# A change to a kernel

A Trainium2 kernel in Tile. Each change is traced through the code before it is run; then its result is given, and at the end why.

## The inputs

From the reference program:

~~~python
D_MODEL = 1024
BATCH = 1
SEQ = 256
DEPTH = 1
HEAD_DIM = 64
N_HEADS_A = 8
DILATED_PATTERNS = ((128, 1), (512, 4), (2048, 16))
N_HEADS_B = 4
DIFF_V_DIM = 2 * HEAD_DIM
WIDTH_A = N_HEADS_A * HEAD_DIM
WIDTH_B = N_HEADS_B * DIFF_V_DIM
N_ALIBI_HEADS = N_HEADS_A + N_HEADS_B
ALIBI_IDX_A = (0, 1, 3, 4, 6, 7, 9, 10)
ALIBI_IDX_B = (2, 5, 8, 11)
IN_SIZES = (WIDTH_A, WIDTH_A, WIDTH_A,
            N_HEADS_B * 2 * HEAD_DIM, N_HEADS_B * 2 * HEAD_DIM, WIDTH_B,
            D_MODEL, D_MODEL)
IN_TOTAL = sum(IN_SIZES)
Q_BLOCK = 128
MASK_VALUE = -1e30
N_EXPERTS = 32
TOP_K = 4
D_EXPERT = D_MODEL
SWIGLU_ALPHA = 1.702
SWIGLU_LIMIT = 7.0
MOE_BLOCK = 256
LN_EPS = 1e-5
SUBLN_EPS = 1e-5
DEEPNORM_ALPHA = (2.0 * DEPTH) ** 0.25
DEEPNORM_BETA = (8.0 * DEPTH) ** -0.25
kernel_name = "hybrid_dilated_diffattn_moe_encoder"
_drawn_inputs = setup_inputs
def setup_inputs(seed: int = 0) -> dict:
    key = jax.random.key(seed)
    ks = jax.random.split(key, 24)
    f32 = jnp.float32
    def nrm(k, shape, scale):
        return jax.random.normal(k, shape, f32) * scale
    col_scale = np.ones((IN_TOTAL,), np.float32)
    offs = np.concatenate([[0], np.cumsum(IN_SIZES)])
    col_scale[offs[2]:offs[3]] = DEEPNORM_BETA
    col_scale[offs[5]:offs[6]] = DEEPNORM_BETA
    return {
        "x": jax.random.normal(ks[0], (BATCH, SEQ, D_MODEL), f32),
        "w_in": nrm(ks[1], (DEPTH, D_MODEL, IN_TOTAL), D_MODEL ** -0.5) * jnp.asarray(col_scale),
        "b_in": nrm(ks[2], (DEPTH, IN_TOTAL), 0.01),
        "lambda_q1": nrm(ks[3], (DEPTH, HEAD_DIM), 0.1),
        "lambda_k1": nrm(ks[4], (DEPTH, HEAD_DIM), 0.1),
        "lambda_q2": nrm(ks[5], (DEPTH, HEAD_DIM), 0.1),
        "lambda_k2": nrm(ks[6], (DEPTH, HEAD_DIM), 0.1),
        "subln_g": 1.0 + nrm(ks[7], (DEPTH, DIFF_V_DIM), 0.02),
        "w_proj_a": nrm(ks[8], (DEPTH, WIDTH_A, D_MODEL), WIDTH_A ** -0.5),
        "w_proj_b": nrm(ks[9], (DEPTH, WIDTH_B, D_MODEL), WIDTH_B ** -0.5),
        "w_out": nrm(ks[10], (DEPTH, D_MODEL, D_MODEL), D_MODEL ** -0.5 * DEEPNORM_BETA),
        "b_out": nrm(ks[11], (DEPTH, D_MODEL), 0.01),
        "ln1_g": 1.0 + nrm(ks[12], (DEPTH, D_MODEL), 0.02),
        "ln1_b": nrm(ks[13], (DEPTH, D_MODEL), 0.02),
        "w_router": nrm(ks[14], (DEPTH, D_MODEL, N_EXPERTS), D_MODEL ** -0.5),
        "b_router": nrm(ks[15], (DEPTH, N_EXPERTS), 0.01),
        "w_up": nrm(ks[16], (DEPTH, N_EXPERTS, D_MODEL, 2 * D_EXPERT), D_MODEL ** -0.5),
        "b_up": nrm(ks[17], (DEPTH, N_EXPERTS, 2 * D_EXPERT), 0.01),
        "w_down": nrm(ks[18], (DEPTH, N_EXPERTS, D_EXPERT, D_MODEL), D_EXPERT ** -0.5 * DEEPNORM_BETA),
        "b_down": nrm(ks[19], (DEPTH, N_EXPERTS, D_MODEL), 0.01),
        "ln2_g": 1.0 + nrm(ks[20], (DEPTH, D_MODEL), 0.02),
        "ln2_b": nrm(ks[21], (DEPTH, D_MODEL), 0.02),
    }
def setup_inputs(seed=0):
    import zlib
    import numpy as np
    out = dict(_drawn_inputs(seed))
    spreads = {}
    factors = {'lambda_q1': 4.454,
     'lambda_k1': 3.542,
     'lambda_q2': 41.794,
     'subln_g': 6.367,
     'b_out': 4.079,
     'b_router': 4.124,
     'b_up': 8.0,
     'b_down': 8.0,
     'ln2_g': 8.695,
     'ln2_b': 8.113}
    for name, (base, spread) in spreads.items():
        noise = np.random.default_rng([zlib.crc32(name.encode()), seed]).standard_normal(out[name].shape)
        drawn = base * np.exp(spread * noise) if base else spread * noise
        out[name] = __import__('jax').numpy.asarray(drawn.astype(out[name].dtype))
    for name, factor in factors.items():
        out[name] = (out[name] * factor).astype(out[name].dtype)
    return out
~~~

## The kernel

This version passes the check below. Parts that the changes do not touch are left out, as marked.

~~~python
import math
from contextlib import ExitStack
import numpy as np
import concourse.bass as bass
import concourse.tile as tile
from concourse import mybir
from concourse._compat import with_exitstack
F32 = mybir.dt.float32
F32R = mybir.dt.float32r
BF16 = mybir.dt.bfloat16
I32 = mybir.dt.int32
AF = mybir.ActivationFunctionType
ALU = mybir.AluOpType
PSUM = bass.MemoryType.PSUM
DRAM = bass.MemoryType.DRAM
P = 128
D = 1024
T = 256
NT = T // P
KD = D // P
NE = 32
TOPK = 4
CAP = 64
HD = 64
FE = 1024
ALPHA = 2.0 ** 0.25
LAM0 = 0.8 - 0.6 * math.exp(0.0)
EPS = 1e-5
LIMIT = 7.0
SWA = 1.702
BIG = 3.0e38
SLOPES = (2.0 ** (-8.0 * np.arange(1, 13) / 12.0)).astype(np.float32)
IDX_A = (0, 1, 3, 4, 6, 7, 9, 10)
IDX_B = (2, 5, 8, 11)
C_ID, C_TRI, C_IO, C_DIST, C_NLC = 0, 128, 256, 384, 896
C_SEL = 1408
C_ALL = 1440
def constants():
    c = np.zeros((P, C_ALL), np.float32)
    p = np.arange(P)
    c[:, C_ID:C_ID + P] = np.eye(P)
    c[:, C_TRI:C_TRI + P] = (p[:, None] < p[None, :])
    c[:, C_IO:C_IO + P] = (p % CAP + 1)[None, :]
    c[:, C_SEL:] = (p[:, None] % NE == np.arange(NE)[None, :])
    t = np.arange(T)
    d = np.abs(t[:, None] - t[None, :])
    n = (d <= 64).astype(int) + (d % 4 == 0) + (d % 16 == 0)
    nlc = np.where(n > 0, -np.log(np.maximum(n, 1)), 1e30)
    for tt in range(NT):
        c[:, C_DIST + tt * T:C_DIST + (tt + 1) * T] = d[tt * P:(tt + 1) * P]
        c[:, C_NLC + tt * T:C_NLC + (tt + 1) * T] = nlc[tt * P:(tt + 1) * P]
    return c
def bcast(ap, n, inner):
    return bass.AP(tensor=ap.tensor, offset=ap.offset, ap=[[0, n], [1, inner]])
@with_exitstack
def encoder(ctx, tc, x, xt, w_mix, b_in, lam, b_out, ln1b, cols, b_r, w_ex, b_up, b_dn,
            cst, out):
    nc = tc.nc
    V, S, G, PE = nc.vector, nc.scalar, nc.gpsimd, nc.tensor
    big = ctx.enter_context(tc.tile_pool(name="big", bufs=1))
    const = ctx.enter_context(tc.tile_pool(name="const", bufs=1))
    small = ctx.enter_context(tc.tile_pool(name="small", bufs=2))
    moe = ctx.enter_context(tc.tile_pool(name="moe", bufs=1))
    SLOTS = ("a0", "a1", "a2", "qa", "qb", "tab", "v", "pt", "p", "gbc", "oa", "ob", "ga", "bup", "gb", "s1", "s2", "s0", "w0", "w1",
             "x0", "x1")
    def slot(n, dt=F32):
        return big.tile([P, 2048], dt, name=f"r_{n}", tag=f"r_{n}")
    def part(t, lo, n, a):
        return t[:, lo:lo + n].rearrange("p (a b) -> p a b", a=a)
    ident = const.tile([P, P], F32, name="ident")
    io1 = const.tile([P, P], F32, name="io1")
    ones = const.tile([P, P], F32, name="ones")
    V.memset(ones, 1.0)
    epsc = const.tile([P, 1], F32, name="epsc")
    V.memset(epsc, EPS)
    sel = const.tile([P, NE], BF16, name="sel")
    bupp = const.tile([P, 2 * FE], BF16, name="bupp")
    x1 = const.tile([P, NT, D], F32, name="x1")
    posm = const.tile([P, NT, NE], F32, name="posm")
    gat = const.tile([P, NT, NE], F32, name="gat")
    gatT = const.tile([NE + 1, NT, P], F32, name="gatT")
    cnti = const.tile([P, NE + 1], I32, name="cnti")
    here = {}
    stream = [("g", 0), ("u", 0)]
    for e in range(NE):
        stream += [(("g", e + 1), ("d", e), ("u", e + 1)), (("d", e),)][e == NE - 1]
    stream = [(b, e, m) for b, e in stream for m in range(4)]
    LAST = [SLOTS[(stream.index(("u", NE - 2, 0)) + i) % len(SLOTS)] for i in range(2)]
    def load():
        n = len(here)
        b, e, m = stream[n]
        r = slot(SLOTS[n % len(SLOTS)])
        here[b, e, m] = part(r, 0, 2048, 2)
        c = 1024 if n == len(stream) - 1 else 2048
        for i in range(0, 2048, c):
            nc.sync.dma_start(r[:, i:i + c], w_ex[e, 4 * "gud".index(b) + m, :, i:i + c])
    def weights(b, e):
        while (b, e, 3) not in here:
            load()
        return lambda k: here[b, e, k // 2][:, k % 2]
    with ExitStack() as c1:
        c1.enter_context(tc.manual_schedule())
        psm = c1.enter_context(tc.tile_pool(name="psm", bufs=4, space=PSUM))
        pss = c1.enter_context(tc.tile_pool(name="pss", bufs=1, space=PSUM))
        pst = c1.enter_context(tc.tile_pool(name="pst", bufs=2, space=PSUM))
        xraw = x1.rearrange("p a (c t) -> p (a c) t", t=T)
        xtv = xt.rearrange("(k p) t -> p k t", p=P)
        sl = [slot(n) for n in ("s0", "s1", "s2")]
        slabs = {}
        def load_slab(n, c=2048):
            slabs[n] = sl[n % 3]
            for i in range(0, 2048, c):
                nc.sync.dma_start(slabs[n][:, i:i + c], w_mix[n, :, i:i + c])
        slabs[0] = sl[0]
        for k in range(0, 4, 2):
            nc.sync.dma_start(xraw[:, k:k + 2], xtv[:, k:k + 2])
            nc.sync.dma_start(slabs[0][:, k * 512:(k + 2) * 512], w_mix[0, :, k * 512:(k + 2) * 512])
        nc.sync.dma_start(xraw[:, 4:], xtv[:, 4:])
        bcol = const.tile([P, 73], F32, name="bcol")
        S.dma_start(bcol, cols[:, 0:73])
        load_slab(1)
        v = part(slot("v"), 0, 2048, NT)
        tb = slot("tab")
        dist, nlc, vbc = (part(tb, a, b, NT) for a, b in ((0, 512), (512, 512), (1024, 1024)))
        nc.sync.dma_start(vbc[:, 0], bcast(b_in[1024:1536], P, 512))
        load_slab(2)
        xs2 = [part(slot(n, F32R), 0, 2048, 4) for n in ("x0", "x1")]
        xhl = [xs2[k // 4][:, k % 4] for k in range(KD)]
        nbq = const.tile([P, 41], F32, name="nbq")
        V.tensor_scalar(nbq, bcol[:, :41], -0.125, None, op0=ALU.mult)
        g08 = const.tile([P, 1], F32, name="g08")
        V.tensor_scalar(g08, bcol[:, 40:41], 1.0 - LAM0, None, op0=ALU.mult)
        ws = [slot("w0", F32R), slot("w1", F32R)]
        pieces_in = {}
        def split(n):
            m, i = n // 4, n % 4
            src = slabs[m][:, i * 512:(i + 1) * 512]
            w = ws[n // 2 % 2][:, n % 2 * 1024:n % 2 * 1024 + 1024]
            h, l = w[:, :512], w[:, 512:]
            if m in (2, 3, 8, 9):
                S.activation(h, src, AF.Copy, scale=-0.125)
                V.scalar_tensor_tensor(l, src, -0.125, h.bitcast(F32), op0=ALU.mult, op1=ALU.subtract)
            else:
                S.copy(h, src)
                (G if i == 3 and m or i == 1 and 0 < m < 18 else V).tensor_sub(l, src, h.bitcast(F32))
            pieces_in[n] = w
            if i == 3 and m + 3 < 28:
                load_slab(m + 3)
        hooks = {}
        def at(n, f, *a):
            hooks.setdefault(n, []).append((f, a))
        def next_piece(n):
            if n + 3 < 28 * 4:
                split(n + 3)
            for f, a in hooks.pop(n - 1, ()):
                f(*a)
            return pieces_in.pop(n)
        def products_f(os, n):
            for i in range(4):
                w = next_piece(n + i)
                for j in range(2):
                    for a in range(2):
                        x2 = xhl[2 * i + a]
                        h, l = (w[:, b + a * 256 + j * P:b + a * 256 + (j + 1) * P] for b in (0, 512))
                        if i == 3 and a == 1:
                            PE.matmul(os[j][:, :T], l, x2[:, :T], start=False, stop=False)
                            PE.matmul(os[j], h, x2, start=False, stop=True)
                        else:
                            PE.matmul(os[j], h, x2, start=i == 0 and a == 0, stop=False)
                            PE.matmul(os[j][:, :T], l, x2[:, :T], start=False, stop=False)
        def products_t(os, n, data, ks, last):
            for i, k in enumerate(ks):
                w = next_piece(n + i)
                for tt in range(NT):
                    h, l = data(k, tt)
                    PE.matmul(os[tt], h, w[:, :512], start=k == 0, stop=False)
                    PE.matmul(os[tt], h, w[:, 512:], start=False, stop=False)
                    PE.matmul(os[tt], l, w[:, :512], start=False, stop=k == last)
        def products_q(o, w, i, tt):
            for a in range(2):
                k = 2 * i + a
                (h, l), wh, wl = merged(k, tt), w[:, a * 256:(a + 1) * 256], w[:, 512 + a * 256:512 + (a + 1) * 256]
                PE.matmul(o, h, wh, start=k == 0, stop=False)
                PE.matmul(o, h, wl, start=False, stop=False)
                PE.matmul(o, l, wh, start=False, stop=k == KD - 1)
        def banks():
            return [psm.tile([P, 512], F32, name="pt", tag="mm") for _ in range(2)]
        qk = [part(slot(n), 0, 2048, 8) for n in ("qa", "qb")]
        gates = [part(slot(n), 0, 2048, NT) for n in ("ga", "gb")]
        gbc = slot("gbc")
        def x_of(k, tt):
            return xhl[k][:, tt * P:(tt + 1) * P], xhl[k][:, T + tt * P:T + (tt + 1) * P]
        def unit(n):
            b, c, u = n // 6, n // 2 % 3, n % 2
            pt = banks()
            if n >= 12 or c == 0:
                products_t(pt, 4 * n, x_of, range(KD), KD - 1)
            else:
                products_f(pt, 4 * n)
            for i in range(2):
# ... lines 201 to 206 left out
                elif c == 0:
                    V.tensor_add(v[:, i, b * 512:b * 512 + 512], pt[i], vbc[:, b])
                else:
                    f = 12 * b + 4 * (c - 1) + 2 * u + i
                    o = qk[b][:, 4 * (c - 1) + 2 * u + i]
                    S.activation(o, pt[i][:, :T], AF.Identity, bias=(bcol if c == 2 else nbq)[:, f:f + 1], scale=1.0)
                    V.tensor_add(o, pt[i][:, T:], o)
        rp, rt = slot("p"), slot("pt")
        ps_ = [part(rp, i * 512, 512, NT) for i in range(4)]
        pTs = [part(rt, i * 512, 512, NT) for i in range(2)]
        tabs_ = [part(rt, 1024 + i * 512, 512, NT) for i in range(2)]
        count = {}
        def turn(name, ts):
            count[name] = count.get(name, -1) + 1
            return ts[count[name] % len(ts)]
        oT = [part(slot(n, F32R), 0, 2048, 8) for n in ("oa", "ob")]
        ob = moe.tile([P, 4, T], F32, name="ob", tag="xe1")
        def table(head, masked):
            t = turn("tab", tabs_)
            if masked:
                S.activation(t, dist, AF.Copy, scale=float(SLOPES[head]))
                G.tensor_add(t, t, nlc)
            else:
                S.activation(t, dist, AF.Copy, scale=float(SLOPES[head]))
            return t
        def softmaxes(b, c, tabs):
            sc = pss.tile([P, 2, NT, T], F32, name="sc")
            for tt in range(NT):
                for j in range(2):
                    js = slice(j * HD, (j + 1) * HD)
                    PE.matmul(sc[:, j, tt], qk[b][js, c, tt * P:(tt + 1) * P], qk[b][js, 4 + c], start=True, stop=True)
            nm = small.tile([P, 4], F32, name="nm")
            z = small.tile([P, 4], F32, name="z")
            ps = []
            for j in range(2):
                p = turn("p", ps_)
                for tt in range(NT):
                    i = 2 * j + tt
                    s = moe.tile([P, T], F32, name="s", tag=("gc", "sg", "at", "y2")[i])
# ... lines 246 to 249 left out
            rz = small.tile([P, 4], F32, name="rz")
# ... lines 251 to 253 left out
        def transposed(p, e):
            tp = pst.tile([P, NT, T], F32, name="pt", tag="tp")
            for st in range(NT):
                for tt in range(NT):
                    PE.transpose(tp[:, st, tt * P:(tt + 1) * P], p[:, tt, st * P:(st + 1) * P], ident)
            t = turn("pT", pTs)
            (S.copy if e is S else V.tensor_copy)(t, tp)
            return t
        def scaled_a(hp):
            ps, rz = held[0, hp]
            for j in range(2):
                V.tensor_scalar(ps[j][:, 0], ps[j][:, 0], rz[:, 2 * j:2 * j + 1], None, op0=ALU.mult)
                S.activation(ps[j][:, 1], ps[j][:, 1], AF.Copy, scale=rz[:, 2 * j + 1:2 * j + 2])
        def turned_a(hp):
            held[0, hp] = [transposed(p, e) for p, e in zip(held[0, hp][0], (S, V))]
        def values_a(hp):
            pts = held.pop((0, hp))
            pv = psm.tile([P, 512], F32, name="pv", tag="mm")[:, :T]
            for st in range(NT):
                for j in range(2):
                    c = (2 * hp + j) * HD
                    PE.matmul(pv[j * HD:(j + 1) * HD], v[:, st, c:c + HD], pts[j][:, st], start=st == 0,
                              stop=st == NT - 1)
            S.copy(oT[0][:, hp], pv)
            V.tensor_sub(oT[0][:, 4 + hp], pv, oT[0][:, hp].bitcast(F32))
        def scaled_b(h):
            (p1, p2), rz = held[1, h]
            nl2 = small.tile([P, 2], F32, name="nl2")
            V.tensor_scalar(nl2, rz[:, 2:4], nlam, None, op0=ALU.mult)
            for tt in range(NT):
                S.activation(p2[:, tt], p2[:, tt], AF.Copy, scale=nl2[:, tt:tt + 1])
                V.scalar_tensor_tensor(p1[:, tt], p1[:, tt], rz[:, tt:tt + 1], p2[:, tt], op0=ALU.mult, op1=ALU.add)
        def turned_b(h):
            held[1, h] = transposed(held[1, h][0][0], S)
        def values_b(h):
            dT = held.pop((1, h))
            pv = psm.tile([P, 512], F32, name="pv", tag="mm")[:, :T]
            c = 512 + h * P
            for st in range(NT):
                PE.matmul(pv, v[:, st, c:c + P], dT[:, st], start=st == 0, stop=st == NT - 1)
            S.copy(ob[:, h], pv)
        def squares_b():
            sq = part(rp, 0, 1024, 4)
            ms = pst.tile([P, 512], F32, name="pt", tag="tp")
            for h in range(4):
                S.activation(sq[:, h], ob[:, h], AF.Square)
                for tt in range(NT):
                    i = 2 * h + tt
                    PE.matmul(ms[:, i:i + 1], sq[:, h, tt * P:(tt + 1) * P], ones[:, 0:1], start=True, stop=True)
            S.activation(rq, ms[:, 0:8], AF.Sqrt, bias=epsc, scale=1.0 / P)
            V.reciprocal(rq, rq)
        def subln_b():
            rb = pss.tile([P, 8, P], F32, name="sc")
            for i in range(8):
                PE.matmul(rb[:, i], rq[:, i:i + 1].to_broadcast([P, P]), ident, start=True, stop=True)
            for h in range(4):
                V.scalar_tensor_tensor(ob[:, h], ob[:, h], g08, rb[:, 2 * h:2 * h + 2].rearrange("p a b -> p (a b)"),
                                       op0=ALU.mult, op1=ALU.mult)
        def parts_b():
            S.copy(oT[1][:, 0:4], ob)
            V.tensor_sub(oT[1][:, 4:8], ob, oT[1][:, 0:4].bitcast(F32))
        rq = small.tile([P, 8], F32, name="rq")
        lamt = moe.tile([P, 4, HD], F32, name="lamt", tag="oh", bufs=2)
        wr = moe.tile([P, KD, NE], F32, name="wr", tag="ot", bufs=2)
        trif = moe.tile([P, P], F32, name="trif", tag="ot", bufs=2)
        brr = small.tile([1, NE], F32, name="brr")
        def small_loads():
            nc.sync.dma_start(tb[:, 0:1024], cst[:, C_DIST:C_DIST + 1024])
            nc.sync.dma_start(ident, cst[:, C_ID:C_ID + P])
            nc.sync.dma_start(vbc[:, 1], bcast(b_in[2560:3072], P, 512))
            nc.sync.dma_start(lamt.rearrange("p a b -> p (a b)"), bcast(lam, P, 4 * HD))
        def more_loads():
            nc.sync.dma_start(wr.rearrange("p a b -> p (a b)"), cols[:, 73:73 + KD * NE])
            nc.sync.dma_start(brr, b_r[None, :])
            nc.sync.dma_start(trif, cst[:, C_TRI:C_TRI + P])
            nc.sync.dma_start(io1, cst[:, C_IO:C_IO + P])
            nc.sync.dma_start(sums, cst[:, C_SEL:])
        def x_loads():
            for tt in range(NT):
                nc.sync.dma_start(xs[:, tt], x[tt * P:(tt + 1) * P])
            nc.sync.dma_start(bo, bcast(b_out, P, D))
        def gate_rows():
            nc.sync.dma_start(gbc, bcast(b_in[3072:5120], P, 2048))
        def lambdas():
            lp = moe.tile([P, 2, HD], F32, name="lp", tag="og")
            V.tensor_mul(lp, lamt[:, 0:2], lamt[:, 2:4])
            ls = small.tile([P, 2], F32, name="ls")
            V.tensor_reduce(ls, lp, axis=mybir.AxisListType.X, op=ALU.add)
            le = small.tile([P, 2], F32, name="le")
            S.activation(le, ls, AF.Exp)
            V.tensor_sub(nlam, le[:, 1:2], le[:, 0:1])
            V.tensor_scalar(nlam, nlam, -LAM0, None, op0=ALU.add)
# ... lines 346 to 360 left out
        def bias_op():
            if bias_ops:
                bias_ops.pop(0)()
        xs = x1
        bo = moe.tile([P, D], F32, name="bo", tag="xe0")
        def residual_in(tt):
            V.scalar_tensor_tensor(xs[:, tt], xs[:, tt], ALPHA, bo, op0=ALU.mult, op1=ALU.add)
        def sigmoids(br, c):
            g = gates[br][:, :, c:c + 512]
            S.activation(g, g, AF.Sigmoid)
        wrg = moe.tile([P, KD, NE], F32, name="wrg", tag="oh", bufs=2)
        sums = const.tile([P, NE], F32, name="sums")
        lgb = const.tile([1, NE], F32, name="lgb")
        csm = const.tile([P, NE], F32, name="csm")
        lgbb = const.tile([P, NE], F32, name="lgbb")
        ones16 = const.tile([P, P], BF16, name="ones16")
        tri16 = const.tile([P, P], BF16, name="tri16")
        def router_parts(i):
# ... lines 379 to 382 left out
            elif i == 1:
                pl = pst.tile([P, 512], F32, name="pt", tag="tp")
# ... lines 385 to 392 left out
            else:
                pl = pst.tile([P, 512], F32, name="pt", tag="tp")
                PE.matmul(pl[:, 64:64 + NE], ones[0:1], lgb, start=True, stop=True)
                V.tensor_copy(lgbb, pl[:, 64:64 + NE])
        nlam = const.tile([P, 1], F32, name="nlam")
        def x_parts(k):
            q, xr = slice(k % 4, k % 4 + 2), xraw[:, k:k + 2]
            S.copy(xs2[k // 4][:, q, :T], xr)
            V.tensor_sub(xs2[k // 4][:, q, T:], xr, xs2[k // 4][:, q, :T].bitcast(F32))
        dummy = small.tile([P, 1], F32, name="dummy")
        tables = {}
        def tables_a(hp):
            tables[0, hp] = [table(IDX_A[2 * hp + j], True) for j in range(2)]
        def table_b(h):
            tables[1, h] = [table(IDX_B[h], False)] * 2
        def scores(b, c):
            softmaxes(b, c, tables.pop((b, c)))
# ... lines 410 to 447 left out
        def merged(k, tt):
            return mh[:, k, tt * P:(tt + 1) * P], ml[:, k, tt * P:(tt + 1) * P]
        def merge(h, br):
            pt = banks()
            products_t(pt, 80 + 8 * h + 4 * br, lambda k, tt: (oT[br][:, k, tt * P:(tt + 1) * P],
                                                              oT[br][:, 4 + k, tt * P:(tt + 1) * P]), range(4), 3)
            for tt in range(NT):
                c = slice(h * 512, (h + 1) * 512)
                g = gates[br][:, tt, c]
                V.tensor_mul(g, pt[tt], g)
                if br:
                    V.tensor_add(g, g, gates[0][:, tt, c])
        def merged_turned(h, tts):
            for tt in tts:
                tp = pst.tile([P, 4, P], F32, name="pt", tag="tp")
                for k in range(4):
                    PE.transpose(tp[:, k], gates[1][:, tt, (4 * h + k) * P:(4 * h + k + 1) * P], ident)
                o = slice(4 * h, 4 * h + 4), slice(tt * P, (tt + 1) * P)
                S.copy(mh[:, o[0], o[1]], tp)
                V.tensor_sub(ml[:, o[0], o[1]], tp, mh[:, o[0], o[1]].bitcast(F32))
# ... lines 468 to 474 left out
        st = const.tile([P, NT, 4, 6], F32, name="st")
        lgq = pss.tile([P, NT, 512], F32, name="lgq", tag="sc")
        lgp = lgq[:, :, P:P + NE]
        lq = moe.tile([P, NT, P], F32, name="lq", tag="og")
        def turned_x(u, tt, xT):
            tp = pst.tile([P, 2, P], F32, name="pt", tag="tp")
            for j in range(2):
                PE.transpose(tp[:, j], xs[:, tt, (2 * u + j) * P:(2 * u + j + 1) * P], ident)
            S.copy(xT[:, tt], tp)
        def logits(u, tt, xT):
            for j in range(2):
                k = 2 * u + j
                g = slice(k % 4 * NE, (k % 4 + 1) * NE)
                if u < 3:
                    PE.matmul(lgq[g, tt, :P], wrg[:, k], xT[:, tt, j], start=k < 4, stop=k >= 2)
                else:
                    PE.matmul(lgp[:, tt], xT[:, tt, j], wrg[:, k], start=False, stop=j == 1)
        def summed(u, tt, py):
            xq = xs[:, tt, u * 256:(u + 1) * 256]
            V.tensor_add(xq, py[tt], xq)
            V.bn_stats(st[:, tt, u], xq)
        mv = small.tile([P, NT, 2], F32, name="mv")
        rs = small.tile([P, NT], F32, name="rs")
        ri = small.tile([P, NT], F32, name="ri")
        nmr = small.tile([P, NT], F32, name="nmr")
        lg = const.tile([P, NT, NE], F32, name="lg")
        top = const.tile([P, NT, 8], F32, name="top")
        nv1 = small.tile([P, NT], F32, name="nv1")
        rep = const.tile([P, NT, NE], F32, name="rep")
        ex = const.tile([P, NT, NE], F32, name="ex")
        s16 = const.tile([P, NT, NE], BF16, name="s16")
        zs = small.tile([P, NT], F32, name="zs")
        V.memset(top, BIG)
        def stats(tt):
            V.bn_aggr(mv[:, tt], st[:, tt].rearrange("p a b -> p (a b)"))
            S.activation(rs[:, tt:tt + 1], mv[:, tt, 1:2], AF.Sqrt, bias=epsc, scale=1.0)
            V.reciprocal(ri[:, tt:tt + 1], rs[:, tt:tt + 1])
        def normed(tt):
            t = slice(tt, tt + 1)
            V.scalar_tensor_tensor(nmr[:, t], mv[:, tt, 0:1], -1.0, ri[:, t], op0=ALU.mult, op1=ALU.mult)
            for q in range(2):
                c = slice(q * 512, (q + 1) * 512)
                S.activation(x1[:, tt, c], xs[:, tt, c], AF.Identity, bias=nmr[:, t], scale=ri[:, t])
        def largest(tt):
            V.scalar_tensor_tensor(lg[:, tt], lgp[:, tt], ri[:, tt:tt + 1], lgbb, op0=ALU.mult, op1=ALU.add)
            t8 = small.tile([P, 8], F32, name="t8")
            V.max(t8, lg[:, tt])
            V.tensor_copy(top[:, tt, :TOPK], t8[:, :TOPK])
            V.match_replace(rep[:, tt], top[:, tt], lg[:, tt], -BIG)
            V.tensor_scalar(s16[:, tt], rep[:, tt], -1e38, None, op0=ALU.is_lt)
        xTs = [moe.tile([P, NT, 2, P], F32, name="xT", tag=t) for t in ("gc", "sg", "at", "y2")]
        def both(f, u):
            for tt in range(NT):
                f(u, tt, xTs[u])
        def logit_sums():
            for tt in range(NT):
                PE.matmul(lgp[:, tt], lq[:, tt], sums, start=True, stop=False)
# ... lines 532 to 535 left out
        py = banks()
# ... lines 537 to 540 left out
        py = banks()
# ... lines 542 to 545 left out
        for tt in range(NT):
            summed(2, tt, [p[:, :256] for p in py])
        py = [p[:, :256] for p in banks()]
        pieces = [next_piece(108 + i) for i in range(4)]
        def quarter(tt, i):
            products_q(py[tt], pieces[i], i, tt)
# ... lines 552 to 556 left out
        for tt in range(NT):
# ... lines 558 to 570 left out
        spare = psm.tile([P, 512], F32, name="pt", tag="mm")
        def spare_products(n):
            for _ in range(n):
                PE.matmul(spare[:, :P], ident, ident, start=True, stop=True)
# ... lines 575 to 583 left out
        rk = pst.tile([P, 512], F32, name="pt", tag="tp")
        for tt in range(NT):
# ... lines 586 to 593 left out
    def onehot(pos):
        oh = moe.tile([P, NT, 2, CAP], F32, name="oh", tag="oh", bufs=2)
        sh = [P, NT, 2, CAP]
        V.tensor_tensor(oh, io1[:, :].rearrange("p (a b) -> p a b", a=2)[:, None].to_broadcast(sh),
                        pos[:, :, :, None].to_broadcast(sh), op=ALU.is_equal)
        return oh
    def gather_half(ps, oh, xe, h, tag="m", also=None):
        px = ps.tile([P, 4, P], F32, name="px", tag=tag)
# ... lines 602 to 612 left out
    def gates_of(ps, oh, i, g):
        sh = [P, NT, 2, CAP]
        og = moe.tile([P, NT, 2, CAP], F32, name="og", tag="og")
        V.tensor_mul(og, oh[:, :, i:i + 1].to_broadcast(sh), g[:, :, None, None].to_broadcast(sh))
        po = ps.tile([P, NT, P], F32, name="po", tag="m")
        for tt in range(NT):
            PE.transpose(po[:, tt], og[:, tt].rearrange("p a b -> p (a b)"), ident)
        ot = moe.tile([P, NT, P], F32, name="ot", tag="ot", bufs=2)
        V.tensor_copy(ot, po)
        return ot
    def up(ps, tag, xe, i, w, bias, o, hooks=()):
        pu = ps.tile([P, 512], F32, name="p" + tag)
        hooks = dict(hooks)
        for h in range(2):
            bias(pu[h * CAP:(h + 1) * CAP], o + h * 512)
        for k in range(KD):
            for h in range(2):
                PE.matmul(pu[h * CAP:(h + 1) * CAP], xe[:, k, i * CAP:(i + 1) * CAP],
                          w(k)[:, h * 512:(h + 1) * 512], start=False, stop=k == KD - 1)
            if k in hooks:
                hooks[k]()
        return pu
    def gate(pg):
        gc = moe.tile([P, 512], F32, name="gc", tag="gc")
        V.tensor_scalar(gc, pg, LIMIT, None, op0=ALU.min)
        sg = moe.tile([P, 512], F32, name="sg", tag="sg")
        S.activation(sg, gc, AF.Sigmoid, scale=SWA)
        V.tensor_mul(sg, sg, gc)
        return sg
    def glu(pu, sg):
        uc = moe.tile([P, 512], F32, name="uc", tag="gc")
        V.tensor_scalar(uc, pu, LIMIT, -LIMIT, op0=ALU.min, op1=ALU.max)
        V.scalar_tensor_tensor(uc, uc, 1.0, sg, op0=ALU.add, op1=ALU.mult)
        return uc
    def turned(ps, a):
        pa = ps.tile([P, 4, P], F32, name="pa", tag="m")
        for j in range(4):
            PE.transpose(pa[:, j], a[:, j * P:(j + 1) * P], ident)
        at = moe.tile([P, 4, P], F32, name="at", tag="at")
        S.copy(at, pa)
        return at
    def down(ps, at, w):
        pd = ps.tile([P, 512], F32, name="pd")
        for k in range(KD):
            for dh in range(2):
                PE.matmul(pd[dh * CAP:(dh + 1) * CAP], at[:, k % 4, k // 4 * CAP:(k // 4 + 1) * CAP],
                          w(k)[:, dh * 512:(dh + 1) * 512], start=k == 0, stop=k == KD - 1)
        y = moe.tile([P, 512], F32, name="y2", tag="y2")
        S.copy(y, pd)
        return y
    def routed(o, tt, dh, ot, y, start, stop):
        q = slice(dh * CAP, (dh + 1) * CAP)
        PE.matmul(o, ot[q, tt], y[q], start=start, stop=stop)
    with ExitStack() as c2:
        acc_ps = c2.enter_context(tc.tile_pool(name="acc_ps", bufs=1, space=PSUM, reuse_waits="tile"))
        ps = c2.enter_context(tc.tile_pool(name="ps", bufs=1, space=PSUM, reuse_waits="tile"))
        acc = [[acc_ps.tile([P, 512], F32, name=f"acc{tt}{dh}") for dh in range(2)] for tt in range(NT)]
        ordered = ExitStack()
        ordered.enter_context(tc.manual_schedule())
        def softmax4():
            V.tensor_scalar(nv1, top[:, :, 0], -1.0, None, op0=ALU.mult)
            for tt in range(NT):
                S.activation(ex[:, tt], lg[:, tt], AF.Exp, bias=nv1[:, tt:tt + 1], scale=1.0)
            V.tensor_mul(ex, ex, s16)
            V.tensor_reduce(zs, ex, axis=mybir.AxisListType.X, op=ALU.add)
            S.activation(dummy, zs[:, 0:1], AF.Sigmoid)
            V.reciprocal(zs, zs)
            V.tensor_mul(gat, ex, zs[:, :, None].to_broadcast([P, NT, NE]))
        def counts():
            ct = ps.tile([P, NE], F32, name="ct", tag="m")
            for tt in range(NT):
                PE.matmul(ct, ones16, s16[:, tt], start=tt == 0, stop=tt == NT - 1)
            cnt = const.tile([P, NE + 1], F32, name="cnt")
            V.tensor_copy(cnt[:, :NE], ct)
            V.tensor_reduce(cnt[:, NE:], cnt[:, :NE], axis=mybir.AxisListType.X, op=ALU.max)
            V.tensor_copy(cnti, cnt)
        V.memset(gatT[NE:NE + 1], ALPHA)
        def bias_rows(dh):
            bdn = moe.tile([NE + 1, 512], F32, name="bdn", tag="y")
            S.dma_start(bdn[:NE], b_dn[:, dh * 512:(dh + 1) * 512])
            S.dma_start(bdn[NE:], ln1b[None, dh * 512:(dh + 1) * 512])
            return bdn
        def turned_gates():
            gt = ps.tile([P, T], F32, name="gt", tag="m")
            for tt in range(NT):
                PE.transpose(gt[:NE, tt * P:(tt + 1) * P], gat[:, tt], ident)
            V.tensor_copy(gatT[:NE], gt[:NE].rearrange("e (a b) -> e a b", a=NT))
        def down_biases(dh, bdn):
            for tt in range(NT):
                PE.matmul(acc[tt][dh], gatT[:, tt], bdn, start=False, stop=False)
        def spread(c, m):
            pr = ps.tile([P, 512], F32, name="pr", tag="m")
            for k in range(4):
                PE.matmul(pr[:, k * P:(k + 1) * P], bcol[:, c + k:c + k + 1].to_broadcast([P, P]), m, start=True, stop=True)
            return pr
        def residual(dh):
            ai = moe.tile([P, P], F32, name="ai", tag="og")
            V.tensor_scalar(ai, ident, ALPHA, None, op0=ALU.mult)
            pr = spread(41 + 4 * dh, ai)
            for tt in range(NT):
                xg = moe.tile([P, 512], F32, name="xg", tag="y")
                V.tensor_mul(xg, x1[:, tt, dh * 512:(dh + 1) * 512], pr)
                PE.matmul(acc[tt][dh], ident, xg, start=False, stop=False)
        def bias_of(e):
            def bias(o, c):
                PE.matmul(o, sel[:, e:e + 1].to_broadcast([P, CAP]), bupp[:, c:c + 512], start=True, stop=False)
            return bias
        xes, ohs, ots, ys, acts = {}, {}, {}, {}, {}
        def prepare(q):
            ohs[q] = onehot(posm[:, :, 2 * q:2 * q + 2])
            xes[q] = moe.tile([P, KD, P], F32, name="xe", tag=f"xe{q % 2}")
        def gate_of(e, hooks=()):
            acts[e] = gate(up(ps, "g", xes[e // 2], e % 2, weights("g", e), bias_of(e), 0, hooks))
        def up_of(e, hooks=()):
            acts[e] = glu(up(ps, "u", xes[e // 2], e % 2, weights("u", e), bias_of(e), FE, hooks), acts[e])
        def turn_of(e):
            acts[e] = turned(ps, acts[e])
        def down_of(e):
            ys[e] = down(ps, acts.pop(e), weights("d", e))
        def gates_for(e):
            ots[e] = gates_of(ps, ohs[e // 2], e % 2, gat[:, :, e])
        def combine(e):
            ot, y = ots.pop(e), ys.pop(e)
            for tt in range(NT):
                for dh in range(2):
                    routed(acc[tt][dh], tt, dh, ot, y, e == 0, e == NE - 1)
        prepare(0)
        gather_half(ps, ohs[0], xes[0], 0, "m", V)
        def rest_of_first():
            gather_half(ps, ohs[0], xes[0], 1, "pd", V)
            softmax4()
        gate_of(0, {3: rest_of_first})
        up_of(0, {1: counts, 4: lambda: gates_for(0)})
        for e in range(NE):
            n = e + 1
            nq = n // 2 + 1
            more = n % 2 and nq < NE // 2
            def first(n=n, nq=nq):
                prepare(nq)
                gather_half(ps, ohs[nq], xes[nq], 0)
            if n < NE:
                hooks = {5: lambda e=e: turn_of(e)}
                if more:
                    hooks[1] = first
                if n == NE - 1:
                    rows2, fo = (part(slot(n), 0, 2048, 2) for n in LAST)
                    def rows(j, dh):
                        S.copy(rows2[:, j, dh * 512:(dh + 1) * 512], spread(57 + 8 * j + 4 * dh, ident))
                    for k, a in zip((1, 2, 3, 4), ((0, 0), (0, 1), (1, 0), (1, 1))):
                        hooks[k] = lambda a=a: rows(*a)
                gate_of(n, hooks)
            else:
                S.activation(dummy, ots[e][:, 0, 0:1], AF.Sqrt, bias=epsc, scale=0.0)
                turn_of(e)
            down_of(e)
            if n < NE:
                hooks = {2: lambda e=e: combine(e), 6: lambda n=n: gates_for(n)}
                if more:
                    hooks[4] = lambda nq=nq: gather_half(ps, ohs[nq], xes[nq], 1)
                up_of(n, hooks)
            if e in (9, 11):
                bdn = bias_rows((e - 9) // 2)
            if e == 9:
                turned_gates()
            if e in (10, 12):
                down_biases((e - 10) // 2, bdn)
            if e in (17, 19):
                residual((e - 17) // 2)
            if e == 3:
                most = nc.values_load(cnti[0:1, NE:NE + 1], min_val=0, max_val=T)
        combine(NE - 1)
        def final(h):
            ms = small.tile([P, NT, 2], F32, name="ms2")
            rr = small.tile([P, NT], F32, name="rr2")
            rs = small.tile([P, NT], F32, name="rs2")
            nm = small.tile([P, 1], F32, name="nm2")
            sts = [small.tile([P, 2, 6], F32, name=f"st2{tt}") for tt in range(NT)]
            def stats(tt, i):
                V.bn_stats(sts[tt][:, i], h[tt][i])
            def root(tt):
                V.bn_aggr(ms[:, tt], sts[tt].rearrange("p a b -> p (a b)"))
                S.activation(rr[:, tt:tt + 1], ms[:, tt, 1:2], AF.Sqrt, bias=epsc, scale=1.0)
            def block(tt, i):
                c = slice(i * 512, (i + 1) * 512)
                o, r = fo[:, tt, c], rs[:, tt:tt + 1]
                if (tt, i) == (0, 1):
                    S.activation(o, h[tt][i], AF.Identity, bias=nm, scale=r)
                    G.tensor_mul(o, o, rows2[:, 0, c])
                    G.tensor_add(o, o, rows2[:, 1, c])
                else:
                    V.scalar_tensor_tensor(o, h[tt][i], ms[:, tt, 0:1], rows2[:, 0, c], op0=ALU.subtract, op1=ALU.mult)
                    V.scalar_tensor_tensor(o, o, r, rows2[:, 1, c], op0=ALU.mult, op1=ALU.add)
                ((S if (tt, i) == (0, 1) else nc.sync)).dma_start(out[tt * P:(tt + 1) * P, c], o)
            stats(0, 0)
            stats(0, 1)
            root(0)
            stats(1, 0)
            V.reciprocal(rs[:, 0:1], rr[:, 0:1])
            V.scalar_tensor_tensor(nm, ms[:, 0, 0:1], -1.0, rs[:, 0:1], op0=ALU.mult, op1=ALU.mult)
            stats(1, 1)
            root(1)
            V.reciprocal(rs[:, 1:2], rr[:, 1:2])
            for b in ((0, 0), (1, 0), (1, 1), (0, 1)):
                block(*b)
        final(acc)
        ordered.close()
        with tc.If(most > CAP), ExitStack() as c3:
            dr = c3.enter_context(tc.tile_pool(name="dr", bufs=1, space=DRAM))
            hs = part(slot(SLOTS[0]), 0, 2048, NT)
            for tt in range(NT):
                for i in range(2):
                    V.tensor_copy(hs[:, tt, i * 512:(i + 1) * 512], acc[tt][i])
            pg = part(slot(SLOTS[1]), 0, 2 * NE * NT, NE)
            for tt in range(NT):
                V.tensor_copy(pg[:, :, tt], posm[:, tt])
                V.tensor_copy(pg[:, :, NT + tt], gat[:, tt])
            pgd = dr.tile([P, NE, 2 * NT], F32, name="pgd")
            nc.sync.dma_start(pgd, pg)
            with tc.For_i(0, NE, 1) as e:
                n = nc.values_load(cnti[0:1, bass.ds(e, 1)], min_val=0, max_val=T)
                with tc.If(n > CAP):
                    ws = {}
                    names = iter([n for n in SLOTS[2:] if n not in LAST])
                    for m in range(12):
                        r = slot(next(names))
                        ws["gud"[m // 4], m % 4] = part(r, 0, 2048, 2)
                        nc.sync.dma_start(r, w_ex[bass.ds(e, 1), m].rearrange("a p n -> p (a n)"))
                    r2 = slot(next(names))
                    rc = slot(next(names))
                    bt = r2[0:1]
                    nc.sync.dma_start(bt, b_up[bass.ds(e, 1)])
                    pc = rc[:, 0:2 * NT]
                    nc.sync.dma_start(pc, pgd[:, bass.ds(e, 1)].rearrange("p a c -> p (a c)"))
                    def bias(o, c):
                        PE.matmul(o, ones[0:1, :CAP], bt[:, c:c + 512], start=True, stop=False)
                    for m, b0 in enumerate((CAP, 3 * CAP)):
                        with tc.If(n > b0):
                            pos = small.tile([P, NT, 2], F32, name="pos")
                            for i in range(2):
                                V.tensor_scalar(pos[:, :, i], pc[:, :NT], float(-b0 - i * CAP), None, op0=ALU.add)
                            oh = onehot(pos)
                            xe = moe.tile([P, KD, P], F32, name="xe", tag="xe0")
                            for h in range(2):
                                gather_half(ps, oh, xe, h)
                            for i in range(2):
                                w = lambda b: lambda k: ws[b, k // 2][:, k % 2]
                                ot = gates_of(ps, oh, i, pc[:, NT:])
                                sg = gate(up(ps, "g", xe, i, w("g"), bias, 0))
                                a = glu(up(ps, "u", xe, i, w("u"), bias, FE), sg)
                                y = down(ps, turned(ps, a), w("d"))
                                for tt in range(NT):
                                    for dh in range(2):
                                        pc2 = ps.tile([P, 512], F32, name="pc2", tag="m")
                                        routed(pc2, tt, dh, ot, y, True, True)
                                        hv = hs[:, tt, dh * 512:(dh + 1) * 512]
                                        V.tensor_add(hv, hv, pc2)
            final([[hs[:, tt, i * 512:(i + 1) * 512] for i in range(2)] for tt in range(NT)])
_INS = ["x", "xt", "w_mix", "b_in", "lam", "b_out", "ln1_b", "cols",
        "b_router", "w_ex", "b_up", "b_down", "cst"]
def kernel(**inputs):
    import concourse.bacc as bacc
    from concourse.bass_utils import run_bass_kernel_spmd
    a = {k: np.asarray(v)[0] for k, v in inputs.items()}
    a["xt"] = np.ascontiguousarray(a["x"].T)
    a["lam"] = np.concatenate([a["lambda_q1"], a["lambda_q2"], a["lambda_k1"], a["lambda_k2"]])
    rows = np.concatenate([a[k] for k in ("b_in", "subln_g", "ln1_g", "ln1_b", "ln2_g", "ln2_b")]).reshape(-1, P)
    wr = a["w_router"].reshape(KD, P, NE).transpose(1, 0, 2).reshape(P, KD * NE)
    a["cols"] = np.concatenate([rows.T, wr], axis=1)
    a["cst"] = constants()
    def tiles(w, r0, rows, columns):
        w = w[r0:r0 + rows * P].reshape(rows, P, -1, columns).transpose(2, 1, 0, 3)
        return w.reshape(-1, P, 2048)
    def wide(w):
        h = [tiles(w, r, 4, 512) for r in range(0, len(w), 512)]
        return np.stack(h, axis=1).reshape(-1, P, 2048)
    wi = a["w_in"]
    a["w_mix"] = np.concatenate(
        [wide(wi[:, 1024:1536]), tiles(wi[:, :1024], 0, KD, 256), wide(wi[:, 2560:3072]), tiles(wi[:, 1536:2560], 0, KD, 256)]
        + [wide(wi[:, 3072:])]
        + [wide(a[w][:, h * 512:(h + 1) * 512]) for h in range(2) for w in ("w_proj_a", "w_proj_b")]
        + [wide(a["w_out"][:, :512]), tiles(a["w_out"][:, 512:], 0, KD, 256)])
    up = a["w_up"].reshape(NE, 4, 2, P, 2, FE).transpose(0, 4, 1, 3, 2, 5).reshape(NE, 8, P, 2048)
    dn = a["w_down"].reshape(NE, 4, 2, P, D).transpose(0, 1, 3, 2, 4).reshape(NE, 4, P, 2048)
    a["w_ex"] = np.concatenate([up, dn], axis=1)
    nc = bacc.Bacc("TRN2", target_bir_lowering=False, num_devices=1, dynamic_dma_scratch_size=4096)
    arrays, args = {}, []
    for name in _INS:
        v = np.ascontiguousarray(a[name])
        arrays["in_" + name] = v
        args.append(nc.dram_tensor("in_" + name, v.shape, mybir.dt.from_np(v.dtype), kind="ExternalInput").ap())
    o = nc.dram_tensor("out_0", (T, D), F32, kind="ExternalOutput").ap()
    with tile.TileContext(nc) as tc:
        encoder(tc, *args, o)
    r = run_bass_kernel_spmd(nc, [arrays], core_ids=[0])
    return r.results[0]["out_0"].reshape(1, T, D)
~~~

## The check

Each version is built for the chip and then run in the instruction-level simulator with its race detector on. The run must end, and the outputs must be finite and agree with the reference within bounds. A version can fail by a data race, a semaphore race, a deadlock, NaN or inf, wrong values, a read of memory that it has not written, or a refusal by the build. The simulator fills memory that was never written with NaN and refuses most reads of bytes that still belong to an earlier tile. Tile gives a tile its slot at its first write; tiles of one tag take their slots in the order in which the code first writes them, while other ready work may be reordered; a deadlock over slots is found when the kernel is built. The race detector takes semaphore waits and drains, with what follows from them, as order. Queue order serves between TensorE's matmuls and transposes, except in the row-tile case below; on another engine it does not order a compute instruction's write after an earlier compute instruction's read, whatever the distance. It also counts as data races, when nothing orders them, two engines on one PSUM bank and 32-partition quadrant, reads included; two matmuls from different row tiles of one tiling mode into one bank and quadrant; and two Pool instructions in which different Q7 cores both read or both write the same 16 partitions, the cores being counted from each operand's start partition. A wait on an engine's compute instruction covers its earlier compute instructions. Most reads of SBUF or PSUM bytes last written under another tensor's name are refused, padding included.

## Change 1, to the kernel above

~~~diff
--- before.py
+++ after.py
@@ -53,7 +53,7 @@
 def bcast(ap, n, inner):
     return bass.AP(tensor=ap.tensor, offset=ap.offset, ap=[[0, n], [1, inner]])
 @with_exitstack
-def encoder(ctx, tc, x, xt, w_mix, b_in, lam, b_out, ln1b, cols, b_r, w_ex, b_up, b_dn,
+def encoder(ctx, tc, x, xt, w_mix, b_in, lam, b_out, ln1b, ln2g, ln2b, cols, b_r, w_ex, w_last, b_up, b_dn,
             cst, out):
     nc = tc.nc
     V, S, G, PE = nc.vector, nc.scalar, nc.gpsimd, nc.tensor
@@ -92,8 +92,9 @@
         r = slot(SLOTS[n % len(SLOTS)])
         here[b, e, m] = part(r, 0, 2048, 2)
         c = 1024 if n == len(stream) - 1 else 2048
+        src = w_last[m] if (b, e) == ("d", NE - 1) else w_ex[e, 4 * "gud".index(b) + m]
         for i in range(0, 2048, c):
-            nc.sync.dma_start(r[:, i:i + c], w_ex[e, 4 * "gud".index(b) + m, :, i:i + c])
+            nc.sync.dma_start(r[:, i:i + c], src[:, i:i + c])
     def weights(b, e):
         while (b, e, 3) not in here:
             load()
@@ -756,6 +757,9 @@
                     hooks[1] = first
                 if n == NE - 1:
                     rows2, fo = (part(slot(n), 0, 2048, 2) for n in LAST)
+                    gb2 = moe.tile([2, 512], F32, name="gb2", tag="y")
+                    for j, r in enumerate((ln2g, ln2b)):
+                        S.dma_start(gb2[j:j + 1], r[None, 0:512])
                     def rows(j, dh):
                         S.copy(rows2[:, j, dh * 512:(dh + 1) * 512], spread(57 + 8 * j + 4 * dh, ident))
                     for k, a in zip((1, 2, 3, 4), ((0, 0), (0, 1), (1, 0), (1, 1))):
@@ -764,7 +768,8 @@
             else:
                 S.activation(dummy, ots[e][:, 0, 0:1], AF.Sqrt, bias=epsc, scale=0.0)
                 turn_of(e)
-            down_of(e)
+            if e < NE - 1:
+                down_of(e)
             if n < NE:
                 hooks = {2: lambda e=e: combine(e), 6: lambda n=n: gates_for(n)}
                 if more:
@@ -780,42 +785,93 @@
                 residual((e - 17) // 2)
             if e == 3:
                 most = nc.values_load(cnti[0:1, NE:NE + 1], min_val=0, max_val=T)
-        combine(NE - 1)
+        at, ot = acts.pop(NE - 1), ots.pop(NE - 1)
+        weights("d", NE - 1)
+        pds = [ps.tile([P, 512], F32, name="pd2", tag=t) for t in ("pd", "pg")]
+        sts = [small.tile([P, 2, 6], F32, name=f"st2{tt}") for tt in range(NT)]
+        hg = moe.tile([P, NT, 512], F32, name="hg", tag="xe0")
+        def last_products(m, ks):
+            for k in ks:
+                w = part(here["d", NE - 1, 2 * m + k // 4].rearrange("p a b -> p (a b)"), 0, 2048, 4)
+                PE.matmul(pds[m][k % 2 * CAP:(k % 2 + 1) * CAP], at[:, k % 4, k // 4 * CAP:(k // 4 + 1) * CAP],
+                          w[:, k % 4], start=k < 2, stop=k >= KD - 2)
+        def last_sums(m):
+            y = moe.tile([P, 512], F32, name="yl", tag=("y2", "gc")[m])
+            S.copy(y[:, :256], pds[m][:, :256])
+            V.tensor_copy(y[:, 256:], pds[m][:, 256:])
+            for tt in range(NT):
+                PE.matmul(acc[tt][m], ot[:, tt], y, start=False, stop=True)
+        def stats(m, tt):
+            V.bn_stats(sts[tt][:, m], acc[tt][m])
+        last_products(0, range(KD))
+        last_sums(0)
+        for tt in range(NT):
+            stats(0, tt)
+        for tt in range(NT):
+            V.tensor_mul(hg[:, tt], acc[tt][0], rows2[:, 0, :512])
+        last_products(1, range(KD))
+        last_sums(1)
+        ms2 = small.tile([P, NT, 2], F32, name="ms2")
+        rr = small.tile([P, NT], F32, name="rr2")
+        rs = small.tile([P, NT], F32, name="rs2")
+        mr = small.tile([P, NT, 2], F32, name="mr2")
+        V.memset(mr, 1.0)
+        mrT = moe.tile([2, NT, P], F32, name="mrT", tag="oh", bufs=2)
+        dg = moe.tile([P, NT, P], F32, name="dg", tag="og")
+        def scales(tt):
+            V.bn_aggr(ms2[:, tt], sts[tt].rearrange("p a b -> p (a b)"))
+            S.activation(rr[:, tt:tt + 1], ms2[:, tt, 1:2], AF.Sqrt, bias=epsc, scale=1.0)
+        def shifts(tt):
+            t = slice(tt, tt + 1)
+            V.reciprocal(rs[:, t], rr[:, t])
+            V.scalar_tensor_tensor(mr[:, tt, 0:1], ms2[:, tt, 0:1], -1.0, rs[:, t], op0=ALU.mult, op1=ALU.mult)
+            S.activation(dg[:, tt], ident, AF.Copy, scale=rs[:, t])
+        def first(tt):
+            tp = ps.tile([2, P], F32, name="tp2", tag="m")
+            PE.transpose(tp, mr[:, tt], ident)
+            pb = ps.tile([P, 512], F32, name="pb", tag=("pu", "pd")[tt])
+            PE.matmul(pb, dg[:, tt], hg[:, tt], start=True, stop=False)
+            S.copy(mrT[:, tt], tp)
+            PE.matmul(pb, mrT[:, tt], gb2, start=False, stop=True)
+            return pb
+        def first_out(tt, pb):
+            S.copy(fo[:, tt, :512], pb)
+            S.dma_start(out[tt * P:(tt + 1) * P, :512], fo[:, tt, :512])
+        def second(tt):
+            o, h = fo[:, tt, 512:], acc[tt][1]
+            V.scalar_tensor_tensor(o, h, ms2[:, tt, 0:1], rows2[:, 0, 512:], op0=ALU.subtract, op1=ALU.mult)
+            if tt == 0:
+                shifts(1)
+            V.scalar_tensor_tensor(o, o, rs[:, tt:tt + 1], rows2[:, 1, 512:], op0=ALU.mult, op1=ALU.add)
+            nc.sync.dma_start(out[tt * P:(tt + 1) * P, 512:], o)
+        stats(1, 0)
+        scales(0)
+        stats(1, 1)
+        shifts(0)
+        scales(1)
+        pb = first(0)
+        second(0)
+        first_out(0, pb)
+        first_out(1, first(1))
+        second(1)
+        ordered.close()
         def final(h):
+            sts = [small.tile([P, 2, 6], F32, name=f"st2{tt}") for tt in range(NT)]
             ms = small.tile([P, NT, 2], F32, name="ms2")
             rr = small.tile([P, NT], F32, name="rr2")
             rs = small.tile([P, NT], F32, name="rs2")
-            nm = small.tile([P, 1], F32, name="nm2")
-            sts = [small.tile([P, 2, 6], F32, name=f"st2{tt}") for tt in range(NT)]
-            def stats(tt, i):
-                V.bn_stats(sts[tt][:, i], h[tt][i])
-            def root(tt):
+            for tt in range(NT):
+                for i in range(2):
+                    V.bn_stats(sts[tt][:, i], h[tt][i])
                 V.bn_aggr(ms[:, tt], sts[tt].rearrange("p a b -> p (a b)"))
                 S.activation(rr[:, tt:tt + 1], ms[:, tt, 1:2], AF.Sqrt, bias=epsc, scale=1.0)
-            def block(tt, i):
-                c = slice(i * 512, (i + 1) * 512)
-                o, r = fo[:, tt, c], rs[:, tt:tt + 1]
-                if (tt, i) == (0, 1):
-                    S.activation(o, h[tt][i], AF.Identity, bias=nm, scale=r)
-                    G.tensor_mul(o, o, rows2[:, 0, c])
-                    G.tensor_add(o, o, rows2[:, 1, c])
-                else:
+                V.reciprocal(rs[:, tt:tt + 1], rr[:, tt:tt + 1])
+                for i in range(2):
+                    c = slice(i * 512, (i + 1) * 512)
+                    o, r = fo[:, tt, c], rs[:, tt:tt + 1]
                     V.scalar_tensor_tensor(o, h[tt][i], ms[:, tt, 0:1], rows2[:, 0, c], op0=ALU.subtract, op1=ALU.mult)
                     V.scalar_tensor_tensor(o, o, r, rows2[:, 1, c], op0=ALU.mult, op1=ALU.add)
-                ((S if (tt, i) == (0, 1) else nc.sync)).dma_start(out[tt * P:(tt + 1) * P, c], o)
-            stats(0, 0)
-            stats(0, 1)
-            root(0)
-            stats(1, 0)
-            V.reciprocal(rs[:, 0:1], rr[:, 0:1])
-            V.scalar_tensor_tensor(nm, ms[:, 0, 0:1], -1.0, rs[:, 0:1], op0=ALU.mult, op1=ALU.mult)
-            stats(1, 1)
-            root(1)
-            V.reciprocal(rs[:, 1:2], rr[:, 1:2])
-            for b in ((0, 0), (1, 0), (1, 1), (0, 1)):
-                block(*b)
-        final(acc)
-        ordered.close()
+                    nc.sync.dma_start(out[tt * P:(tt + 1) * P, c], o)
         with tc.If(most > CAP), ExitStack() as c3:
             dr = c3.enter_context(tc.tile_pool(name="dr", bufs=1, space=DRAM))
             hs = part(slot(SLOTS[0]), 0, 2048, NT)
@@ -867,8 +923,8 @@
                                         hv = hs[:, tt, dh * 512:(dh + 1) * 512]
                                         V.tensor_add(hv, hv, pc2)
             final([[hs[:, tt, i * 512:(i + 1) * 512] for i in range(2)] for tt in range(NT)])
-_INS = ["x", "xt", "w_mix", "b_in", "lam", "b_out", "ln1_b", "cols",
-        "b_router", "w_ex", "b_up", "b_down", "cst"]
+_INS = ["x", "xt", "w_mix", "b_in", "lam", "b_out", "ln1_b", "ln2_g", "ln2_b",
+        "cols", "b_router", "w_ex", "w_last", "b_up", "b_down", "cst"]
 def kernel(**inputs):
     import concourse.bacc as bacc
     from concourse.bass_utils import run_bass_kernel_spmd
@@ -894,6 +950,7 @@
     up = a["w_up"].reshape(NE, 4, 2, P, 2, FE).transpose(0, 4, 1, 3, 2, 5).reshape(NE, 8, P, 2048)
     dn = a["w_down"].reshape(NE, 4, 2, P, D).transpose(0, 1, 3, 2, 4).reshape(NE, 4, P, 2048)
     a["w_ex"] = np.concatenate([up, dn], axis=1)
+    a["w_last"] = wide(a["w_down"][NE - 1])
     nc = bacc.Bacc("TRN2", target_bir_lowering=False, num_devices=1, dynamic_dma_scratch_size=4096)
     arrays, args = {}, []
     for name in _INS:
~~~

### Trace

1. Hunks in order.
- Signature and `_INS`: add `ln2g`, `ln2b`, `w_last`; positions match `_INS`.
- `load()`: expert 31's down slabs come from `w_last[m]`, in the same slots.
- At `n == NE - 1`: `gb2` [2, 512], tag "y", two ScalarE DMAs.
- `down_of(31)` and `combine(31)` are removed.
- New tail: `pds` (PSUM tags "pd", "pg"), `hg` ("xe0"), `yl` ("y2", "gc"), `mr`, `mrT` ("oh"), `dg` ("og"), `tp2` ("m"), `pb` ("pu", "pd"), `fo`, `out`.
- `final` is simplified and called only under `tc.If`.
- Host: `w_last = wide(w_down[31])`.

2. Layout of `w_last`. `tiles(w, r, 4, 512)` reshapes rows r..r+512 to (4, P, 2, 512) and transposes to (2, P, 4, 512). `wide` stacks r = 0, 512 on axis 1, so the slab index is 2·(column half) + (row half). The kernel takes `2 * m + k // 4` and `w[:, k % 4]`. For m = 1, k = 5 that is slab 3, block 1: rows 640..767, columns 512..1023, the block for contraction chunk 5. The `at` slice is the one `down` uses for the same k. The indices agree.

3. Flags in `last_products`. k = 0 writes partitions 0–63 with start, k = 1 writes 64–127 with start, and k = 2..7 accumulate on alternate halves. The Trainium skill's page "PSUM — Partial Sum Buffer" says a first matmul clears the bits only in the quadrants it writes, and that groups in different quadrants of a bank are independent. So k = 1 clears quadrants 2–3 and leaves the sum of k = 0 alone. Even chunks sum in the lower half and odd chunks in the upper half.

4. Are the halves added? `gates_of` broadcasts `oh[:, :, i:i + 1]` over both halves, so rows s and 64 + s of `ot` are equal. `PE.matmul(acc[tt][m], ot[:, tt], y, start=False, stop=True)` contracts all 128 partitions and gives gate × (even sum + odd sum). `combine(0)` opened the group with `e == 0`, so the term is added.

5. The two readers in `last_sums(0)`:
`S.copy(y[:, :256], pds[m][:, :256])`
`V.tensor_copy(y[:, 256:], pds[m][:, 256:])`
`pds[0]` is [128, 512] fp32, 2048 bytes a partition, exactly one bank. Both reads cover all 128 partitions, so they share all four quadrants. The same PSUM page counts a ScalarE read beside a VectorE read as a collision, disjoint columns included, and the check counts it too. Does anything order them? Their outputs are disjoint, so no data edge joins them. Both name one tile, and Tile tracks dependencies by bank within a tensor and serialises a same-bank pair from two engines. The VectorE copy therefore waits for the ScalarE copy, for m = 0 and m = 1. This closure rests on Tile's bank tracking, not on a printed wait.

6. PSUM slots. `ps` has `bufs=1` and the tags "pg", "pu", "pd", "m", beside four `acc` banks: 8 banks, and no tag is new. The tiles go as follows.
- `pds[0]` follows the `pd` of `down_of(30)`, read by `S.copy(y, pd)`.
- `pds[1]` follows the `pg` of `gate_of(31)`, read in `gate`.
- `pb` for tt = 0 follows the `pu` read in `glu`.
- `pb` for tt = 1 follows `pds[0]`, whose readers are in `last_sums(0)`.
- `tp2` for tt = 1 follows `tp2` for tt = 0, read by `S.copy(mrT[:, 0], tp)`.

Each earlier reader stands before the next first write in the code, so no slot cycle forms.

7. SBUF slots.
- "y2": `ys[30]` was consumed by `combine(30)`, hook 2 of `up_of(31)`.
- "gc": `uc` of expert 31 was read by `turn_of(31)`.
- "xe0": `xes[14]` serves experts 28 and 29 only. `hg` is 2·512·4 = 4096 bytes, equal to `xe` at 8·128·4.
- "y": the last `xg` was read at e = 19, and `gb2` is 2048 bytes like `bdn`.
- "og": `dg` is 1024 bytes, as `og` is, and `gates_for(31)` is finished.
- "oh" (`bufs=2`): `ohs[14]` and `ohs[15]` hold the two slots. `mrT` takes the slot of `ohs[14]`, at 1024 bytes.

The one new small tag is "mr2". The tags `st2*`, `ms2`, `rr2`, `rs2` have two tiles each against `bufs=2`, the count the two calls of `final` made before.

8. Weight slots. The stream has 96 × 4 = 384 slabs over 22 slots. ("d", 31) is n = 380..383, slots 6..9. ("u", 30) starts at (2 + 3·29 + 2)·4 = 364, slot 12, so `LAST` is slots 12 and 13. The loads after 365 run to 383, which is 364 + 19, slot 9, so none returns to slot 12 or 13. `weights("d", NE - 1)` issues all four loads before the first product.

9. Writers before reads.
- `rows2`: all four quarters come from hooks 1–4 of `gate_of(31)`.
- `sts[0]`: `stats(0, 0)` and `stats(1, 0)` precede `scales(0)`. `stats(1, 1)` precedes `scales(1)`.
- `mr`: the memset fills it with 1.0. `shifts(0)` precedes `first(0)`, and `shifts(1)`, inside `second(0)`, precedes `first(1)`.
- `rs[:, 1:2]` comes from `shifts(1)`, ahead of `second(1)`.
- `gb2`: rows 0 and 1 are both loaded.
- `hg`: both tt are written before `first`.
- `fo`: each quarter is written and then stored. All four quarters of `out` are covered.

10. Arithmetic of `first`. `dg[:, tt]` is diag(rs), so the first matmul gives rs·h·g with `hg` = h·g over columns 0..511. `mrT` holds the rows (−mean·rs, 1) and `gb2` the rows (g, b), so the second adds −mean·rs·g + b. The sum is (h − mean)·rs·g + b. `spread(57 + 8 * j + 4 * dh)` reads columns 57 onward: 40 (`b_in`) + 1 + 8 + 8 = 57 is `ln2_g`, the same vector as `ln2g`. All operands are fp32. With g near 8.7, the two terms are of the size of the output, so the rounding is small.

11. Operand legality. `PE.transpose(tp, mr[:, tt], ident)` takes [128, 2] to [2, 128] fp32 in PSUM from partition 0. `V.tensor_mul(hg, acc, rows2)` and the first op of `second` each have one PSUM tensor input, and the SBUF inputs start at partition 0. `S.activation(dg, ident, AF.Copy, scale=rs[:, t])` uses a [128, 1] fp32 pointer scale. GpSimd no longer appears in the tail.

12. The two matmuls into `pb`. The first has K = 128 and the second K = 2, both starting at partition 0, so both sit at row position 0. They are not different row tiles of one tiling mode. The Trainium skill's page "TensorE: Matmul & The Clock Gate" says matmuls start and end in program order. The second also waits on `S.copy(mrT[:, tt], tp)` through its operand. The transpose in front writes another bank ("m"), so it cannot clear bits in `pb`.

13. Readers of `acc`. In the tail only VectorE reads `acc[tt][m]`, after the matmul that writes it. The old ScalarE read of `acc[0][1]` is gone. `last_sums(1)` writes `acc[tt][1]`, banks other than the `acc[tt][0]` that `stats(0, tt)` and `hg` read. Under `tc.If`, `acc` still holds h, and `final` rewrites `fo` and `out` in a block scheduled as a discrete unit. The body of `gather_half` is partly left out and is not changed.

14. Weighing. No step found a certain fault: layout, flags, slots, first writes and arithmetic all close on printed lines. The riskiest new access is the pair of reads of `pds[m]` in step 5. It closes because `pds = [ps.tile([P, 512], ...)]` makes both reads name one tile, which Tile serialises by bank. If that ordering failed, a data race would be met first. Next comes the K = 2 matmul into `pb`, closed in step 12. The version is expected to pass.

Verdict before the run: it passes the check (chance of passing: 77 in 100).

### Result

The version passed the check.

## Why change 1 passed

A near version failed with a data race:

~~~text
PsumBankConflict: PSUM bank conflict (core 0): PE WRITE(acc00_1948) and the earlier PE WRITE(acc00_1948) both use PSUM bank 0, partitions 0-31, and nothing orders them: the earlier instruction is PE instruction #3389 and engine PE is only synchronized with PE instructions through #3384. PSUM collision: two Tensor Engine matmuls from different row tiles (stationary operands at SBUF partitions 0 and 64, tiling mode 64x128) write the same PSUM bank quadrant (partitions 0-127 and 0-127) without ordering. The PE array runs different row tiles of one tiling mode concurrently; on trn2 this is NRT error 1004 (PSUM_COLLISION) at 4 or more fp32 columns per matmul and silently wrong sums at 1-2 columns [cut]
~~~

From that version to this one (the hunks that bear on the fault; 3 others are left out):

~~~diff
--- before.py
+++ after.py
@@ -788,28 +788,27 @@
         at, ot = acts.pop(NE - 1), ots.pop(NE - 1)
         weights("d", NE - 1)
-        pds = [ps.tile([P, 256], F32, name="pd2", tag=t) for t in ("pd", "pg")]
+        pds = [ps.tile([P, 512], F32, name="pd2", tag=t) for t in ("pd", "pg")]
         sts = [small.tile([P, 2, 6], F32, name=f"st2{tt}") for tt in range(NT)]
         hg = moe.tile([P, NT, 512], F32, name="hg", tag="xe0")
-        def last_products(dh, ks):
+        def last_products(m, ks):
             for k in ks:
-                w = part(here["d", NE - 1, 2 * dh + k // 4].rearrange("p a b -> p (a b)"), 0, 2048, 4)
-                for h in range(2):
-                    PE.matmul(pds[dh][h * CAP:(h + 1) * CAP], at[:, k % 4, k // 4 * CAP:(k // 4 + 1) * CAP],
-                              w[:, k % 4, h * 256:(h + 1) * 256], start=k == 0, stop=k == KD - 1)
-        def last_sums(dh):
-            y = moe.tile([P, 256], F32, name="yl", tag=("y2", "gc")[dh])
-            S.copy(y, pds[dh])
-            for tt in range(NT):
-                for h in range(2):
-                    q = slice(h * CAP, (h + 1) * CAP)
-                    PE.matmul(acc[tt][dh][:, h * 256:(h + 1) * 256], ot[q, tt], y[q], start=False, stop=h == 1)
+                w = part(here["d", NE - 1, 2 * m + k // 4].rearrange("p a b -> p (a b)"), 0, 2048, 4)
+                PE.matmul(pds[m][k % 2 * CAP:(k % 2 + 1) * CAP], at[:, k % 4, k // 4 * CAP:(k // 4 + 1) * CAP],
+                          w[:, k % 4], start=k < 2, stop=k >= KD - 2)
+        def last_sums(m):
+            y = moe.tile([P, 512], F32, name="yl", tag=("y2", "gc")[m])
+            S.copy(y[:, :256], pds[m][:, :256])
+            V.tensor_copy(y[:, 256:], pds[m][:, 256:])
+            for tt in range(NT):
+                PE.matmul(acc[tt][m], ot[:, tt], y, start=False, stop=True)
+        def stats(m, tt):
+            V.bn_stats(sts[tt][:, m], acc[tt][m])
         last_products(0, range(KD))
-        last_products(1, range(2))
         last_sums(0)
         for tt in range(NT):
-            V.bn_stats(sts[tt][:, 0], acc[tt][0])
+            stats(0, tt)
         for tt in range(NT):
             V.tensor_mul(hg[:, tt], acc[tt][0], rows2[:, 0, :512])
-        last_products(1, range(2, KD))
+        last_products(1, range(KD))
         last_sums(1)
         ms2 = small.tile([P, NT, 2], F32, name="ms2")
~~~

The new tail adds expert 31's term into `acc[tt][m]`, and that write could most easily have broken. The rule comes from the message and from the Trainium skill's page "PSUM — Partial Sum Buffer": matmuls from different row tiles of one tiling mode may not write one bank and quadrant unordered, and queue order does not cover them.

The near version's `last_sums` looped over `h` with `ot[q, tt]`, `y[q]`, stationary operands at partitions 0 and 64, into columns 0–255 and 256–511 of one `acc[tt][dh]`. The message names `acc00_1948`, bank 0, those partitions and mode 64x128, and `h` = 1 is the only printed write into `acc[0][0]` whose stationary operand starts at partition 64. The wait on `S.copy(y, pds[dh])` covers the older writes, so #3389 and the later write are `h` = 0 and 1 at tt = 0, dh = 0. Disjoint columns give no protection.

This version keeps it right with `PE.matmul(acc[tt][m], ot[:, tt], y, start=False, stop=True)`: one 128-row matmul per bank. It is exact because `last_products` puts even chunks in partitions 0–63 and odd chunks in 64–127 (`start=k < 2`), and `gates_of` gives both halves of `ot` equal rows.

`combine` also uses `ot[q, tt]`, but there `q` follows `dh`, so each row tile keeps its own bank. On a chip this version is not run.

The trace in hindsight. Step 4 decided it by reading the 128-row matmul into `acc[tt][m]`, though for arithmetic only; row tiles were tested only for `pb`, in step 12.

Step 7 assumes, and no printed line shows, that "`mrT` takes the slot of `ohs[14]`". Nothing hangs on it: `ohs[14]` is prepared at n = 27 and `ohs[15]` at n = 29, and the last reader of either, `gates_for(31)`, stands before the first write of `mrT`.

Step 5 rested on Tile's bank tracking rather than a printed wait; the pass settles it, and step 12's 128-row and 2-row pair, for the simulator only.

To carry over. When a change adds or reshapes matmuls whose stationary operand is a partition slice such as `ot[q, tt]`, list for each PSUM bank and quadrant the start partitions of the stationary operands that write it. Two different starts in one tiling mode collide even on disjoint columns unless a wait or an explicit drain orders them.
